# A change to a kernel

A Trainium2 kernel in raw Bass. Each change is traced through the code before it is run; then its result is given, and at the end why.

## The inputs

From the reference program:

~~~python
D_MODEL = 1024
BATCH = 1
SEQ = 512
DEPTH = 2
DEC_BATCH = 8
DEC_SEQ = 4
PAST_LEN = 2048
PAGE_SIZE = 128
N_MIXERS = 2
N_NSA = (DEPTH + 1) // 2
N_GDN = DEPTH // 2
MEM_LEN = 256
HEAD_DIM = 64
NSA_HEADS = 12
NSA_KV_HEADS = 2
NSA_GROUP = NSA_HEADS // NSA_KV_HEADS
NSA_WIDTH = NSA_HEADS * HEAD_DIM
NSA_KV_COLS = NSA_KV_HEADS * HEAD_DIM
CMP_STRIDE = 16
CMP_BLOCK = 2 * CMP_STRIDE
CMP_HIDDEN = 128
SLC_BLOCK = 64
SLC_TOPN = 16
WINDOW = 512
SLC_QBLOCK = 64
WIN_QBLOCK = 128
GDN_HEADS = 6
GDN_DK = 128
GDN_DV = 128
GDN_WIDTH = GDN_HEADS * GDN_DV
GDN_CONV = 4
GDN_CONV_CH = 2 * GDN_HEADS * GDN_DK + GDN_HEADS * GDN_DV
GDN_CHUNK = 64
XA_HEADS = 4
XA_DIM = 64
XA_WIDTH = XA_HEADS * XA_DIM
MIX_WIDTH = NSA_WIDTH + XA_WIDTH
NSA_MIX_IN = NSA_WIDTH + 6 * NSA_KV_COLS + 3 * NSA_HEADS
NSA_IN = NSA_MIX_IN + XA_WIDTH
GDN_MIX_IN = GDN_CONV_CH + GDN_WIDTH + 2 * GDN_HEADS
GDN_IN = GDN_MIX_IN + XA_WIDTH
D_FF = 4 * D_MODEL
NORM_EPS = 1e-6
L2_EPS = 1e-6
NEG_INF = -1e30
~~~

The reference program's inputs, by name, type and shape:

~~~text
x_prompt: float32 [1, 512, 1024]
x_sample: float32 [8, 4, 1024]
mem_prompt: float32 [1, 256, 1024]
cache_nsa_kv: float32 [160, 128, 1, 4, 2, 64]
cache_nsa_win: float32 [8, 1, 512, 2, 2, 64]
state_gdn_s: float32 [8, 1, 6, 128, 128]
state_gdn_conv: float32 [8, 1, 3, 2304]
cache_mem_kv: float32 [8, 2, 256, 2, 4, 64]
page_table: int32 [8, 16]
norm_mix_g: float32 [2, 1024]
norm_mem_g: float32 [2, 1024]
w_mem_kv: float32 [2, 1024, 512]
nsa_w_in: float32 [1, 1024, 1828]
cmp_pe_k: float32 [1, 32, 64]
cmp_w1_k: float32 [1, 32, 64, 128]
cmp_w2_k: float32 [1, 128, 64]
cmp_pe_v: float32 [1, 32, 64]
cmp_w1_v: float32 [1, 32, 64, 128]
cmp_w2_v: float32 [1, 128, 64]
gdn_w_in: float32 [1, 1024, 3340]
gdn_conv_w: float32 [1, 4, 2304]
gdn_a_log: float32 [1, 6]
gdn_dt_bias: float32 [1, 6]
gdn_norm_g: float32 [1, 128]
w_out: float32 [2, 1024, 1024]
norm_ffn_g: float32 [2, 1024]
w_up: float32 [2, 1024, 4096]
w_down: float32 [2, 4096, 1024]
final_norm_g: float32 [1024]
~~~

## The kernel

This version passes the check below. Parts that the changes do not touch are left out, as marked.

~~~python
from contextlib import ExitStack
import numpy as np
import concourse.bass as bass
from concourse import mybir
F32 = mybir.dt.float32
I32 = mybir.dt.int32
ALU = mybir.AluOpType
ACT = mybir.ActivationFunctionType
AX = mybir.AxisListType
P = 128
D = 1024
KT = D // P
TP, NS, DT = 512, 8, 4
TS = NS * DT
TT_ = TP + TS
HALF = TT_ // 2
MEM = 256
NKV, NG, HD = 2, 6, 64
NPAGE, PAGE = 16, 128
PAST = NPAGE * PAGE
NPHYS = (NS * NPAGE * 5 + 3) // 4
NCB = PAST // 16 - 1
# ... lines 23 to 25 left out
WIN = 512
# ... lines 27 to 30 left out
FFT = 4 * D // P
NSA_T, GDN_T = 15, 27
ROWS = 64
# ... lines 34 to 37 left out
        self.at, self.size = {}, 0
# ... lines 39 to 42 left out
COMMON = Table(("ident", P), ("ones", P), ("g_mix", 2, KT), ("g_mem", 2, KT), ("g_ffn", 2, KT), ("g_fin", KT),
# ... lines 44 to 46 left out
SAMPLE_T = Table(("b_slc", PAST), ("b_win", WIN), ("b_cmp", NCB), ("b_new", DT), ("same", ROWS), ("pick", NS, ROWS),
# ... lines 48 to 50 left out
def view(ap, *shape):
    if len(shape) < 2:
        return ap
    names = "abcd"[:len(shape)]
    return ap.rearrange(f"p ({' '.join(names)}) -> p {' '.join(names)}", **dict(zip(names[1:], shape[1:])))
# ... lines 56 to 69 left out
        self.eng, self.sem, self.n = eng, sem, 0
# ... lines 71 to 78 left out
def build(nc, x_in, mem_in, w_in, common_in, prompt_in, sample_in, gdn_in, pages_in, win_in, mcache_in, conv_in,
          state_in, table_in, y_out, kv_out, win_out, conv_out_p, conv_out_s, state_out_p, state_out_s, mem_out):
    with ExitStack() as ctx:
        sem = lambda name: ctx.enter_context(nc.semaphore(name))
        TOTAL = 53060
        sbuf = ctx.enter_context(nc.sbuf_tensor("sbuf", [P, TOTAL], F32))
        pages_sb = ctx.enter_context(nc.sbuf_tensor("page_table", [1, NS * NPAGE], I32))
        psum = ctx.enter_context(nc.psum_tensor("psum", [P, 8, 512], F32))
        bank = lambda b: psum[:, b, :]
        both = lambda j: psum[:, 2 * j:2 * j + 2, 0:HALF]
        halves_of = lambda ap: view(ap, 2, HALF)
        banks = lambda b, n: psum[:, b:b + n, :].rearrange("p a n -> p (a n)")
        top = Arena(sbuf, 0, TOTAL)
        _, C = top.table(COMMON)
        common_ap = sbuf[:, 0:COMMON.size]
        xT = top.take(KT, TT_)
        hT = top.take(KT, TT_)
        ring = [top.take(2048) for _ in range(4)]
# ... lines 97 to 104 left out
        mixT = hT
        a = rest()
        sq = a.take(2, TT_)
        rstd = a.take(TT_)
# ... lines 109 to 125 left out
        page = [view(sbuf[:, big0 + 8192 * s:big0 + 8192 * (s + 1)], NPAGE, 512) for s in range(2)]
# ... lines 127 to 147 left out
        kcp = a.take(2, NCP)
        vcp = a.take(P, rows=NCP)
        a = free()
        sample_ap, ST = a.table(SAMPLE_T)
        S_NEW, S_WIN, S_WNEW, S_CMP = PAST, PAST + DT, PAST + DT + WIN, PAST + 2 * DT + WIN
# ... lines 153 to 158 stand in the diff
        kc = a.take(2, P)
        vc = a.take(2, P, rows=NCB)
        vnew = a.take(2, P, rows=DT)
# ... lines 162 to 168 stand in the diff
        grt = a.take(36, rows=ROWS)
        sst = a.take(16, rows=ROWS)
        assert a.lo <= norm_end
        wcache = [ring[2][:, 1024 * s:1024 * (s + 1)] for s in range(2)]
        u = view(sbuf[:, pj0 + 8192 - FFT * TT_:pj0 + 8192], FFT, TT_)
# ... lines 174 to 176 left out
        mcache[1] = view(sbuf[:, pj0:pj0 + 8192], NS, 1024)
# ... lines 178 to 208 left out
        in_common, in_x, in_mem, in_table = sem("in_common"), sem("in_x"), sem("in_mem"), sem("in_table")
        in_prompt_t, in_sample_t, in_gdn_t = sem("in_prompt_t"), sem("in_sample_t"), sem("in_gdn_t")
        in_panel = [sem(f"in_panel{s}") for s in range(4)]
        in_cmp = [sem(f"in_cmp{s}") for s in range(2)]
        in_pages = [sem(f"in_pages{s}") for s in range(2)]
        in_mcache, in_mkv1, in_conv = sem("in_mcache"), sem("in_mkv1"), sem("in_conv")
        in_state = [sem(f"in_state{i}") for i in range(3)]
        stored, mem_stored = sem("stored"), sem("mem_stored")
        state_stored = [sem(f"state_stored{i}") for i in range(3)]
        chain_act, chain_dve = sem("chain_act"), sem("chain_dve")
        mem_sq, mem_ss, mem_std, memn_ready, memkv_ready = map(sem, ("mem_sq", "mem_ss", "mem_std", "memn_ready",
                                                                     "memkv_ready"))
        pe_out = sem("pe_out")
        act_out = sem("act_out")
        dve_out = sem("dve_out")
        u_ready = sem("u_ready")
        sq_ready, sq_used, ss_done, std_ready, h_ready = map(sem, ("sq_ready", "sq_used", "ss_done", "std_ready",
                                                                   "h_ready"))
        xs_ready, xm_ready, xp_ready, xt_done, xpt_ready, xo_done, mix_mem = map(
            sem, ("xs_ready", "xm_ready", "xp_ready", "xt_done", "xpt_ready", "xo_done", "mix_mem"))
        qm_ready, xmax_ready = sem("qm_ready"), sem("xmax_ready")
        vg_done, vg_ready, w1_used, pab_ready, phid_ready, pkv_done, pkv_ready = map(
            sem, ("vg_done", "vg_ready", "w1_used", "pab_ready", "phid_ready", "pkv_done", "pkv_ready"))
        xtp_ready, psum_ready, kcp_zeroed = sem("xtp_ready"), sem("psum_ready"), sem("kcp_zeroed")
        qs_ready, ps_done, ps_read, pmax_ready, pexp_ready, pp_ready = map(
            sem, ("qs_ready", "ps_done", "ps_read", "pmax_ready", "pexp_ready", "pp_ready"))
        pt_done, pt_ready, po_done, prompt_done = map(sem, ("pt_done", "pt_ready", "po_done", "prompt_done"))
        cab_ready, hsum_ready, hid_ready, kvc_done, kvc_ready = map(
            sem, ("cab_ready", "hsum_ready", "hid_ready", "kvc_done", "kvc_ready"))
        qb_ready, vnew_done, vnew_ready, sc_done, cmax_ready, cexp_ready, cp_ready, imp_done = map(
            sem, ("qb_ready", "vnew_done", "vnew_ready", "sc_done", "cmax_ready", "cexp_ready", "cp_ready",
# ... lines 240 to 245 stand in the diff
        cn_sq, cn_ss, cn_std, cn_rec, cn_bc, cn_ready = map(sem, ("cn_sq", "cn_ss", "cn_std", "cn_rec", "cn_bc",
                                                                  "cn_ready"))
        bex_ready, kv_done, vb_ready = map(sem, ("bex_ready", "kv_done", "vb_ready"))
        qs_done, qs_read = sem("qs_done"), sem("qs_read")
        ug_ready, gc_done, gc_ready, dexp_ready, kq_done, bm_ready, tr_done, tr_ready, trd_ready = map(
            sem, ("ug_ready", "gc_done", "gc_ready", "dexp_ready", "kq_done", "bm_ready", "tr_done",
                  "tr_ready", "trd_ready"))
        inv_pe, inv_act, inv_dve = [[sem(f"inv_{e}{x}") for x in range(2)] for e in ("pe", "act", "dve")]
        wt_done, nwt_ready, vn_done, vn_ready, oc_done, oc_ready, sup_mm, sup_done = map(
            sem, ("wt_done", "nwt_ready", "vn_done", "vn_ready", "oc_done", "oc_ready", "sup_mm", "sup_done"))
        wm_ready, vx_ready, snew_mm, snew_ready, vns_done, vns_ready = map(
            sem, ("wm_ready", "vx_ready", "snew_mm", "snew_ready", "vns_done", "vns_ready"))
# ... lines 258 to 278 left out
        evac_base = dict(nsa_in=0, up0=NSA_T, gdn_in=NSA_T + 32, up1=NSA_T + 32 + GDN_T,
                         out0=0, down0=8, out1=16, down1=24)
        def panel_uses(slot, i):
            return i // 4 + 1 - (1 if slot == 2 and i > wbase["window"] else 0)
        ident, ones = C["ident"], C["ones"]
        block = ctx.enter_context(nc.Block())
        @block.sync
        def _(sp):
            sp.dma_start(common_ap, common_in).then_inc(in_common, 16)
            sp.dma_start(memT, mem_in).then_inc(in_mem, 16)
            def panel(i):
                slot = i % 4
                if i >= 4:
                    f = free_at[i - 4]
                    if f == "w1":
                        sp.wait_ge(w1_used, NS + 1)
                    elif f == "window":
                        sp.wait_ge(seq_done, NS)
                        for b in range(2):
                            sp.wait_ge(win_stored[b], 16 * (NS // 2))
# ... lines 299 to 307 stand in the diff
            sp.wait_ge(mem_stored, 32)
            sp.dma_start(mcache[0], mcache_in[0].rearrange("s p n -> p s n")).then_inc(in_mcache, 16)
            for i in range(4, 14):
                panel(i)
            sp.wait_ge(in_table, 16)
            def pages(s, cols, landed):
                for p in range(NPAGE):
                    v = sp.value_load(pages_sb[0:1, s * NPAGE + p:s * NPAGE + p + 1], min_val=0, max_val=NPHYS - 1)
                    sp.dma_start(page[s % 2][:, p, cols], pages_in[bass.ds(v, 1), :, cols].rearrange("a p n -> (a p) n"))\
                        .then_inc(landed[s % 2], 16)
            def for_compression(s):
                if s >= 2:
                    sp.wait_ge(w1_used, s)
                pages(s, slice(0, 2 * P), in_cmp)
            def for_attention(s):
                if s >= 2:
                    sp.wait_ge(seq_done, s - 1)
                pages(s, slice(2 * P, 4 * P), in_pages)
                if s == 0:
                    sp.wait_ge(pe_out, 4 + NSA_T)
                if s >= 2:
                    sp.wait_ge(win_stored[s % 2], 16 * (s // 2))
                sp.dma_start(wcache[s % 2], win_in[s]).then_inc(in_pages[s % 2], 16)
            sp.wait_ge(mix_mem, 5)
            sp.dma_start(prompt_ap, prompt_in).then_inc(in_prompt_t, 16)
            for_compression(0)
            for_attention(0)
            sp.wait_ge(prompt_done, 24)
            sp.dma_start(sample_ap, sample_in).then_inc(in_sample_t, 16)
            for_compression(1)
            for s in range(1, NS):
                if s + 1 < NS:
# ... lines 340 to 345 stand in the diff
                    sp.wait_ge(dve_out, 16)
                    sp.dma_start(mcache[1], mcache_in[1].rearrange("s p n -> p s n")).then_inc(in_mcache, 16)
                    sp.dma_start(gdn_ap, gdn_in).then_inc(in_gdn_t, 16)
                    sp.dma_start(mkv[1], mem_out[1]).then_inc(in_mkv1, 16)
                    sp.dma_start(cbuf, conv_in).then_inc(in_conv, 16)
            for i in range(wbase["out1"], wbase["out1"] + 4):
                panel(i)
            for h in range(GH):
                if h == 0:
                    sp.wait_ge(conv_done, 19)
                    sp.wait_ge(mix_mem, 10)
                    sp.wait_ge(conv_stored, 32)
                if h >= 3:
                    sp.wait_ge(state_stored[h % 3], 16 * (h // 3))
                sp.dma_start(sg[h % 3], state_in[h]).then_inc(in_state[h % 3], 16)
# ... lines 361 to 363 left out
        def _(pool):
# ... lines 365 to 367 left out
            pool.wait_ge(act_out, 12)
            pool.dma_start(kv_out, proj[:, CK:WV + 1, :]).then_inc(stored, 16)
            for s in range(NS):
                pool.wait_ge(in_pages[s % 2], 16 * (NPAGE + 1) * (s // 2 + 1))
                pool.dma_start(win_out[s], wcache[s % 2]).then_inc(win_stored[s % 2], 16)
# ... lines 373 to 391 left out
        ident, ones = C["ident"], C["ones"]
        groups = lambda n: sum(m % 4 + 2 for m in range(n))
        def pe_nsa_prompt(pe):
# ... lines 395 to 440 left out
            def values(n):
                g, qt = n // 4, n % 4
                pe.wait_ge(pp_ready, n + 1)
                def turn(q):
                    pt = bank(5 + (groups(n) + q) % 2)
                    if groups(n) + q > 1:
                        pe.wait_ge(pt_ready, groups(n) + q - 1)
                    if q <= qt:
                        for r in range(4):
                            last = pe.transpose(pt[:, P * r:P * (r + 1)], s_sb[n % 3][:, r, P * q:P * (q + 1)], ident)
                    else:
                        for kv in range(NKV):
                            last = pe.transpose(pt[0:NCP, P * kv:P * (kv + 1)], scp[n % 3][:, kv, 0:NCP], ident)
                    last.then_inc(pt_done, 1)
# ... lines 455 to 476 left out
        def act_nsa_prompt(act, own):
# ... lines 478 to 489 left out
            for kind in range(2):
                act.wait_ge(psum_ready, kind + 1)
                f(phid[:, kind, :, 0:NCP], phid[:, kind, :, 0:NCP], ACT.Silu, bias=pebias[:, kind:kind + 1])\
# ... lines 493 to 495 left out
            for kv in range(NKV):
                r = slice(64 * kv, 64 * kv + 64)
                f(kcp[r, kv, :], bank(6)[r, 0:NCP], ACT.Copy)
            f(vcp, bank(7)[0:NCP, 0:P], ACT.Copy).then_inc(pkv_ready, 1)
            def queries(g):
# ... lines 501 to 516 stand in the diff
                if q <= n % 4:
                    f(ptp[(groups(n) + q) % 3].rearrange("p r q -> p (r q)"), pt, ACT.Copy).then_inc(pt_ready, 1)
                else:
# ... lines 520 to 531 stand in the diff
            tt, ts, stt = dve.tensor_tensor, dve.tensor_scalar, dve.scalar_tensor_tensor
            dve.memset(kcp, 0.0).then_inc(kcp_zeroed, 1)
            for kind in range(2):
                for kv in range(NKV):
                    src_ = proj[64 * kv:64 * kv + 64, CK + kind, 0:TP].rearrange("p (c l two) -> p two l c", two=2, l=8)
# ... lines 537 to 586 left out
        def pe_nsa_sample(pe):
            mm = pe.matmul
            w1 = [view(ring[kind], 16, P) for kind in range(2)]
            def compress(s, quarters):
                if 0 in quarters:
                    pe.wait_ge(in_cmp[s % 2], 16 * NPAGE * (s // 2 + 1))
                    if s:
                        pe.wait_ge(vnew_ready, s)
                        pe.wait_ge(kvc_ready, s)
                    else:
                        pe.wait_ge(prompt_done, 24)
                for quarter in quarters:
                    kind, half = quarter // 2, quarter % 2
                    for lp in range(8):
                        last = mm(bank(6 + kind)[:, 2 * P * half:2 * P * (half + 1)], w1[kind][:, 8 * half + lp, :],
                                  page[s % 2][:, :, P * kind + 16 * lp:P * kind + 16 * lp + 16],
                                  start=lp == 0, stop=lp == 7)
                if 3 in quarters:
                    last.then_inc(w1_used, 1)
# ... lines 606 to 621 left out
            def scores(s):
# ... lines 623 to 626 left out
                pg, kn = page[s % 2], slice(TP + DT * s, TP + DT * (s + 1))
                for j in range(4):
                    mm(bank(j)[0:ROWS, :], qb, pg[:, 4 * j:4 * j + 4, 256:384], start=True, stop=True)
                mm(bank(4)[0:ROWS, :], qb, wcache[s % 2][:, 0:WIN], start=True, stop=True)
                mm(bank(5)[0:ROWS, 0:DT], qb, proj[:, SK, kn], start=True, stop=True)
                mm(bank(5)[0:ROWS, DT:2 * DT], qb, proj[:, WK, kn], start=True, stop=True)
                mm(bank(5)[0:ROWS, 16:16 + NCB], qb, kc[:, s % 2, 0:NCB], start=True, stop=True).then_inc(sc_done, 1)
            def importance(s):
# ... lines 635 to 676 stand in the diff
            def halves(s):
                act.wait_ge(w1_used, s + 2)
                for kind in range(2):
                    if s:
                        act.wait_ge(hsum_ready, 2 * s)
                    for half in range(2):
                        last = f(cab[:, kind, half, :].rearrange("p (k g c) -> p k g c", k=2, g=NPAGE),
                                 bank(6 + kind)[:, 2 * P * half:2 * P * (half + 1)]
                                 .rearrange("p (g k c) -> p k g c", k=2, g=NPAGE), ACT.Copy)
                last.then_inc(cab_ready, 1)
            def hidden(s):
                if s:
                    act.wait_ge(kvc_done, s)
                for kind in range(2):
                    act.wait_ge(hsum_ready, 2 * s + kind + 1)
                    last = f(chid[:, kind, :, 0:NCB],
                             cab[:, kind, 0, :].rearrange("p (k c) -> p k c", k=2)[:, :, 0:NCB], ACT.Silu,
                             bias=pebias[:, kind:kind + 1])
# ... lines 695 to 697 left out
                f(vc[:, s % 2, :], bank(6)[0:NCB, P:2 * P], ACT.Copy).then_inc(kvc_ready, 1)
            halves(0)
            hidden(0)
            for s in range(NS):
                act.wait_ge(vnew_done, s + 1)
                if s:
                    act.wait_ge(seq_done, s)
                f(vnew.rearrange("p b c -> p (b c)"), bank(7)[0:DT, 0:2 * P], ACT.Copy)
                f(grt, bank(7)[0:ROWS, 256:292], ACT.Copy).then_inc(vnew_ready, 1)
# ... lines 707 to 726 stand in the diff
            tt, ts = dve.tensor_tensor, dve.tensor_scalar
            dve.wait_ge(in_sample_t, 16)
            own(dve.memset(qb, 0.0))
            own(dve.memset(sel, 0.0))
            def queries(s):
                if s:
                    dve.wait_ge(sc_done, s)
                kn = slice(TP + DT * s, TP + DT * (s + 1))
                for kv in range(NKV):
                    r = slice(64 * kv, 64 * kv + 64)
                    ts(qb[r, 32 * kv:32 * kv + 24].rearrange("p (g t) -> p g t", g=NG), proj[r, Q0:Q0 + NG, kn],
                       HD ** -0.5, None, ALU.mult)
                dve.tensor_copy(vst[:, 0, :], proj[:, SV, kn])
                dve.tensor_copy(vst[:, 1, :], proj[:, WV, kn]).then_inc(qb_ready, 1)
            def half_sum(s):
                dve.wait_ge(cab_ready, s + 1)
                for kind in range(2):
                    h = [cab[:, kind, i, :].rearrange("p (k c) -> p k c", k=2) for i in range(2)]
                    tt(h[0][:, :, 0:NCB], h[0][:, :, 0:NCB], h[1][:, :, 1:NCB + 1], ALU.add).then_inc(hsum_ready, 1)
            queries(0)
            half_sum(0)
            for s in range(NS):
                cmp_ = ssc[:, S_CMP:S_CMP + NCB]
                dve.wait_ge(sc_done, s + 1)
                tt(ssc[:, S_NEW:S_NEW + DT], bank(5)[0:ROWS, 0:DT], ST["b_new"][0:ROWS, :], ALU.add)
# ... lines 752 to 772 stand in the diff
                own(tt(eq, eq, ST["lower"][0:ROWS, :, :], ALU.mult))
# ... lines 774 to 792 stand in the diff
                for kv in range(NKV):
                    r = slice(64 * kv, 64 * kv + 64)
                    last = dve.tensor_copy(mixT[r, 0:NG, TP + DT * s:TP + DT * (s + 1)],
                                           bank(0)[r, 32 * kv:32 * kv + 24].rearrange("p (g t) -> p g t", g=NG))
                last.then_inc(seq_done, 1)
        CHUNKS = [(P, slice(P * i, P * (i + 1)), 3, 3) for i in range(4)] + [(TS, slice(TP, TT_), 1, 0)]
        HALVES = ((0, 3), (3, 6))
# ... lines 800 to 803 left out
        def row_sums(pe, first, tiles):
            for c in range(tiles):
                pe.wait_ge(cn_sq, first + c + 1)
# ... lines 807 to 812 left out
        def spread_rows(pe, first, tiles, turn):
            pe.wait_ge(cn_rec, turn)
            for c in range(tiles):
                if c >= 2:
                    pe.wait_ge(cn_ready, first + c - 1)
# ... lines 818 to 971 left out
        def row_roots(act, first, tiles, scale):
            act.wait_ge(cn_ss, first + tiles)
            act.activation(rinv[0:2 * tiles, :], bank(7)[0:2 * tiles, 0:HALF], ACT.Sqrt,
                           bias=C["eps"][0:2 * tiles, :], scale=scale).then_inc(cn_std, 1)
# ... lines 976 to 1039 left out
        def dve_convolution(dve, own):
            tt, ts, stt = dve.tensor_tensor, dve.tensor_scalar, dve.scalar_tensor_tensor
# ... lines 1042 to 1071 left out
        def dve_gdn(dve, own):
            tt, ts, stt = dve.tensor_tensor, dve.tensor_scalar, dve.scalar_tensor_tensor
# ... lines 1074 to 1098 left out
            for ci, (R, cols, squares, merges) in enumerate(CHUNKS):
# ... lines 1100 to 1103 left out
                half = lambda t, x: t[0:R, HALVES[x][0]:HALVES[x][1], 0:R]
# ... lines 1105 to 1139 left out
                def add(t, pair, x):
# ... lines 1141 to 1178 left out
                for h in range(GH):
# ... lines 1180 to 1185 left out
                    tt(sg[h % 3], sg[h % 3], view(banks(6, 2), NS, P), ALU.add).then_inc(snew_ready, 1)
# ... lines 1187 to 1192 left out
            for c in range(6):
                dve.wait_ge(cn_bc, 12 + c + 1)
                x = halves_of(mixT[:, c, :])
                own(stt(out=x, in0=x, scalar=C["g_o"], in1=both(c % 2), op0=ALU.mult, op1=ALU.mult))
                tt(mixT[:, c, :], mixT[:, c, :], gproj[:, GZ + c, :], ALU.mult).then_inc(cn_ready, 1)
# ... lines 1198 to 1204 stand in the diff
                def tile(i, j, t):
                    if not isinstance(t, int) or t >= 2:
                        pe.wait_ge(evac, eb + t - 1)
                    for k in range(ktiles):
                        hp = j // 2 if ktiles == KT else 2 * j + k // 16
                        slot = (wb + hp) % 4
                        if (ktiles == KT and j % 2 == 0 and k == 0) or (ktiles != KT and k % 16 == 0):
                            pe.wait_ge(in_panel[slot], 16 * (panel_uses(slot, wb + hp) + i))
                        if ktiles == KT:
# ... lines 1214 to 1243 stand in the diff
                    wk, wv = view(ring[2 * l], KT, MEM), view(ring[2 * l + 1], KT, MEM)
                    for hp in range(2):
                        for k in range(KT):
                            last = mm(bank(1 + 2 * l)[:, MEM * hp:MEM * (hp + 1)], wk[:, k, P * hp:P * (hp + 1)],
                                      memn[:, l, k, :], start=k == 0, stop=k == KT - 1)
                    last.then_inc(pe_out, 1)
                    pe.wait_ge(in_panel[2 * l + 1], 16)
                    for m in range(2):
                        for k in range(KT):
                            last = mm(bank(2 + 2 * l)[:, MEM * m:MEM * (m + 1)], memn[:, l, k, P * m:P * (m + 1)],
                                      wv[:, k, :], start=k == 0, stop=k == KT - 1)
                    last.then_inc(pe_out, 1)
            def memory_attention(l):
# ... lines 1257 to 1260 left out
                pe.wait_ge(act_out, (NSA_T, NSA_T + 32 + GDN_T)[l])
# ... lines 1262 to 1315 left out
                if l:
                    row_sums(pe, 0, 12)
                for n in range(5):
                    if n < 2:
                        scores(n + 2)
# ... lines 1321 to 1352 stand in the diff
            f = act.activation
# ... lines 1354 to 1369 stand in the diff
                    f(gproj[:, t - 2, 0:TP], cacc[:, t % 2, :], ACT.Silu).then_inc(conv_done, 1)
                if t == 22:
                    act.wait_ge(conv_acc, 19)
                    f(gproj[:, 0:18, TP:TT_], sacc.rearrange("p c s t -> p c (s t)"), ACT.Silu).then_inc(conv_done, 1)
                if t == GZ + GH:
                    act.wait_ge(act_out, evac_base["gdn_in"] + GZ + GH)
# ... lines 1376 to 1378 left out
            def copy_out(name, dst, after=lambda t: None):
                for t in range(TILES[name]):
                    act.wait_ge(pe_out, obase[name] + t + 1)
                    f(halves_of(dst[:, t, :]), both(t % 2), ACT.Copy).then_inc(act_out, 1)
                    after(t)
            def up_out(l):
                with act.Fori(0, 16) as i:
                    for j in range(2):
                        dst = u[:, bass.ds(2 * i + j, 1), :].rearrange("p a n -> p (a n)")
                        act.wait_ge(pe_out, obase[f"up{l}"] + 1 + j + 2 * i)
                        act.nop(nofuse=True)
                        f(halves_of(dst), both(j), ACT.Relu).then_inc(act_out, 1)
# ... lines 1391 to 1402 stand in the diff
                        f((mkv0, mkv1_tmp)[l][:, 512 * half:512 * (half + 1)], bank(1 + 2 * l + half), ACT.Copy)\
                            .then_inc(memkv_ready, 1)
            def memory_attention(l):
                b = mb[l]
                def exps(n):
                    heads = 4 if n < 4 else 1
                    act.wait_ge(xmax_ready, 5 * l + n + 1)
                    if n >= 2:
                        act.wait_ge(xt_done, 5 * l + n - 1)
                    for r in range(heads):
                        last = f(b["sm"][n % 2][:, r, :], bank(2 * (n % 2) + r // 2)[:, MEM * (r % 2):MEM * (r % 2 + 1)]
                                 if n < 4 else bank(0)[:, 0:MEM], ACT.Exp, scale=HD ** -0.5,
                                 bias=b["stat"][:, n % 2, r:r + 1], accum_out=b["stat"][:, n % 2, 4 + r:5 + r])
                    last.then_inc(xs_ready, 1)
                def turned(n):
# ... lines 1418 to 1423 left out
                    for m in range(2):
                        last = f(b["pt"][n % 2][:, m, 0:heads, :].rearrange("p r q -> p (r q)"),
                                 bank(4 + m)[:, 0:P * heads], ACT.Copy)
                    last.then_inc(xpt_ready, 1)
                exps(0)
                for n in range(5):
# ... lines 1430 to 1437 stand in the diff
            act_nsa_sample(act, own)
            norm(1)
            up_out(0)
            norm(2)
            copy_out("gdn_in", gproj, convolved)
# ... lines 1443 to 1452 left out
        def _(dve):
            own = Chain(dve, chain_dve)
            tt, ts, stt = dve.tensor_tensor, dve.tensor_scalar, dve.scalar_tensor_tensor
            def norm(n, gain):
                dve.wait_ge(std_ready, n + 1)
                own(dve.reciprocal(rstd, rstd))
                for k in range(KT):
                    stt(out=hT[:, k, :], in0=xT[:, k, :], scalar=gain[:, k:k + 1], in1=rstd, op0=ALU.mult,
                        op1=ALU.mult).then_inc(h_ready, 1)
# ... lines 1462 to 1466 left out
            def memory_kv():
                dve.wait_ge(mem_std, 1)
                own(dve.reciprocal(rstdm, rstdm))
                for l in range(2):
                    for k in range(KT):
                        stt(out=memn[:, l, k, :], in0=memT[:, k, :], scalar=C["g_mem"][:, l, k:k + 1], in1=rstdm,
                            op0=ALU.mult, op1=ALU.mult).then_inc(memn_ready, 1)
            def memory_attention(l):
# ... lines 1475 to 1478 left out
                for hp in range(2):
                    for hh in range(2):
                        r = slice(64 * hh, 64 * hh + 64)
                        dst = b["qm"][r, :].rearrange("p (s c) -> p s c", s=NS)
                        at = P * hp + 8 * hp + 4 * hh
# ... lines 1484 to 1539 left out
def constants():
# ... lines 1541 to 1556 left out
    kv, g, t = row // 32, row % 32 // 4, row % 4
    real = g < NG
    sl = np.where(real, slopes[np.minimum(6 * kv + g, 11)], 0).astype(f)[:, None]
    def rows(a):
# ... lines 1561 to 1590 left out
def kernel(**inputs):
# ... lines 1592 to 1615 left out
    nsa_in = np.concatenate([heads(w[:, 0:768]), w[:, 768:1536], w[:, 1572:1828], gates], 1)
# ... lines 1617 to 1619 left out
    out0 = np.concatenate([heads(wo[0][:768].T).T, wo[0][768:]], 0)
# ... lines 1621 to 1624 left out
    kv = a["cache_nsa_kv"][:, :, 0]
# ... lines 1626 to 1628 left out
    win = np.concatenate([wn[:, :, 0].reshape(NS, WIN, P).transpose(0, 2, 1),
# ... lines 1630 to 1668 left out
~~~

## The check

Each version is built for the chip and then run in the instruction-level simulator with its race detector on. The run must end, and the outputs must be finite and agree with the reference within bounds. A version can fail by a data race, a semaphore race, a deadlock, NaN or inf, wrong values, a read of memory that it has not written, or a refusal by the build. The simulator fills memory that was never written with NaN and refuses most reads of bytes that still belong to an earlier tile.

## Change 1, to the kernel above

~~~diff
--- before.py
+++ after.py
@@ -153,6 +153,7 @@
         ssc = a.take(S_CMP + NCB + 1, rows=ROWS)
         pts = a.take(20, ROWS)
         ptcs = a.take(ROWS, rows=NCB)
+        rank = ring[3][0:ROWS, :]
         cab = a.take(2, 2, 2 * P)
         a.lo = work0
         chid = a.take(2, 2, P)
@@ -162,7 +163,7 @@
         ptn = a.take(2, ROWS, rows=DT)
         imp = a.take(NSLC, rows=ROWS)
         sel = a.take(NSLC, rows=ROWS)
-        impc = ssc[:, 1800:1800 + P]
+        impc = rank[:, 1800:1800 + P]
         qb = a.take(ROWS)
         vst = a.take(2, DT)
         gr = a.take(3, rows=ROWS)
@@ -240,6 +241,7 @@
                   "imp_done"))
         smax_ready, sexp_ready, sp_ready, spt_done, spt_ready, so_done, seq_done = map(
             sem, ("smax_ready", "sexp_ready", "sp_ready", "spt_done", "spt_ready", "so_done", "seq_done"))
+        wmax_ready, wexp_ready, slc_biased = map(sem, ("wmax_ready", "wexp_ready", "slc_biased"))
         win_stored = [sem("win_stored0"), sem("win_stored1")]
         conv_acc, conv_done, couts_ready, conv_stored = map(sem, ("conv_acc", "conv_done", "couts_ready", "conv_stored"))
         ba_done, ban_ready, gate_pre, gat_ready = map(sem, ("ba_done", "ban_ready", "gate_pre", "gat_ready"))
@@ -299,9 +301,10 @@
                     else:
                         sp.wait_ge(pe_out, f)
                 sp.dma_start(ring[slot], w_in[src[i]]).then_inc(in_panel[slot], 16)
-            for i in range(4):
+            panel(0)
+            sp.dma_start(xT, x_in).then_inc(in_x, 16)
+            for i in range(1, 4):
                 panel(i)
-            sp.dma_start(xT, x_in).then_inc(in_x, 16)
             sp.dma_start(pages_sb[:, :], table_in).then_inc(in_table, 16)
             sp.wait_ge(memn_ready, 2 * KT)
             sp.wait_ge(pe_out, 4)
@@ -340,6 +343,8 @@
                     for_compression(s + 1)
                 for_attention(s)
             for i in range(15, wbase["gdn_in"] + 14):
+                if i == 15:
+                    sp.wait_ge(smax_ready, NS)
                 panel(i)
                 if i == wbase["gdn_in"] + 3:
                     sp.wait_ge(pe_out, obase["gdn_in"])
@@ -501,16 +506,17 @@
                 if g >= 2:
                     act.wait_ge(ps_done, 4 * (g - 1))
                 f(qs[:, g % 2, :], proj[:, Q0 + g, 0:TP], ACT.Copy, scale=HD ** -0.5).then_inc(qs_ready, 1)
-            def exps(n):
+            def exps(n, rows):
                 nk, st = P * (n % 4 + 1), stp[:, n % 3, :]
                 act.wait_ge(pmax_ready, n + 1)
-                for r in range(4):
+                for r in rows:
                     f(s_sb[n % 3][:, r, 0:nk], s_sb[n % 3][:, r, 0:nk], ACT.Exp, bias=st[:, r:r + 1],
                       accum_out=st[:, 8 + r:9 + r])
-                for kv in range(NKV):
+                for kv in range(NKV if 3 in rows else 0):
                     last = f(scp[n % 3][:, kv, 0:NCP], scp[n % 3][:, kv, 0:NCP], ACT.Exp, bias=st[:, 4 + kv:5 + kv],
                              accum_out=st[:, 12 + kv:13 + kv])
-                last.then_inc(pexp_ready, 1)
+                if 3 in rows:
+                    last.then_inc(pexp_ready, 1)
             def turned(n, q):
                 pt = bank(5 + (groups(n) + q) % 2)
                 act.wait_ge(pt_done, groups(n) + q + 1)
@@ -520,12 +526,14 @@
                     f(ptc.rearrange("p r q -> p (r q)"), pt[0:NCP, 0:2 * P], ACT.Copy).then_inc(pt_ready, 1)
             queries(0)
             queries(1)
-            exps(0)
+            exps(0, range(4))
             for n in range(24):
                 for q in range(n % 4 + 2):
                     turned(n, q)
-                    if q == 0 and n < 23:
-                        exps(n + 1)
+                    if n < 23 and n % 4 == 0 and q == 1:
+                        exps(n + 1, range(4))
+                    elif n < 23 and q in (1, 2):
+                        exps(n + 1, range(2 * q - 2, 2 * q))
                     if q == 1 and n % 4 == 2 and n // 4 + 2 < NG:
                         queries(n // 4 + 2)
         def dve_nsa_prompt(dve, own):
@@ -635,42 +643,56 @@
                 pe.wait_ge(cp_ready, s + 1)
                 mm(bank(5)[0:ROWS, 0:NCB], ST["same"][0:ROWS, :], ssc[:, S_CMP:S_CMP + NCB], start=True, stop=True)\
                     .then_inc(imp_done, 1)
+            def turn(s, to, at, n):
+                for j in range(n):
+                    last = pe.transpose(to[:, ROWS * j:ROWS * (j + 1)], ssc[:, at + P * j:at + P * (j + 1)],
+                                        ident[0:ROWS, 0:ROWS])
+                return last
+            def turn_window(s):
+                pe.wait_ge(slc_biased, s + 1)
+                turn(s, bank(3), S_WIN, 4)
+                pe.transpose(bank(3)[0:DT, 4 * ROWS:5 * ROWS], ssc[:, S_WNEW:S_WNEW + DT], ident[0:ROWS, 0:ROWS])\
+                    .then_inc(spt_done, 1)
+            o = bank(0)[:, 0:ROWS]
+            def window_values(s):
+                pe.wait_ge(spt_ready, 4 * s + 1)
+                for j in range(4):
+                    mm(o, wcache[s % 2][:, WIN + P * j:WIN + P * (j + 1)], pts[:, 16 + j, :], start=j == 0, stop=False)
+                mm(o, vnew[:, 1, :], ptn[:, 1, :], start=False, stop=False)
             def values(s):
                 pe.wait_ge(sp_ready, s + 1)
-                for b in range(3):
-                    for j in range(8 if b < 2 else 4):
-                        at = P * (8 * b + j) if b < 2 else S_WIN + P * j
-                        last = pe.transpose(bank(1 + b)[:, ROWS * j:ROWS * (j + 1)], ssc[:, at:at + P],
-                                            ident[0:ROWS, 0:ROWS])
-                    last.then_inc(spt_done, 1)
+                for b in range(2):
+                    turn(s, bank(1 + b), 8 * P * b, 8).then_inc(spt_done, 1)
                 pe.transpose(bank(4)[0:NCB, 0:ROWS], ssc[:, S_CMP:S_CMP + NCB], ident[0:ROWS, 0:ROWS])
-                pe.transpose(bank(4)[0:DT, 64:128], ssc[:, S_NEW:S_NEW + DT], ident[0:ROWS, 0:ROWS])
-                pe.transpose(bank(4)[0:DT, 128:192], ssc[:, S_WNEW:S_WNEW + DT], ident[0:ROWS, 0:ROWS])\
+                pe.transpose(bank(4)[0:DT, 64:128], ssc[:, S_NEW:S_NEW + DT], ident[0:ROWS, 0:ROWS])\
                     .then_inc(spt_done, 1)
-                o = bank(0)[:, 0:ROWS]
-                for j in range(20):
-                    if j in (0, 8, 16):
-                        pe.wait_ge(spt_ready, 4 * s + j // 8 + 1)
-                    lhs = page[s % 2][:, j, 384:512] if j < 16 else wcache[s % 2][:, WIN + P * (j - 16):WIN + P * (j - 15)]
-                    mm(o, lhs, pts[:, j, :], start=j == 0, stop=False)
+                for j in range(16):
+                    if j in (0, 8):
+                        pe.wait_ge(spt_ready, 4 * s + j // 8 + 2)
+                    mm(o, page[s % 2][:, j, 384:512], pts[:, j, :], start=False, stop=False)
                 pe.wait_ge(spt_ready, 4 * s + 4)
                 mm(o, vc[:, s % 2, :], ptcs, start=False, stop=False)
-                for br in range(2):
-                    last = mm(o, vnew[:, br, :], ptn[:, br, :], start=False, stop=br == 1)
-                last.then_inc(so_done, 1)
+                mm(o, vnew[:, 0, :], ptn[:, 0, :], start=False, stop=True).then_inc(so_done, 1)
             pe.wait_ge(in_sample_t, 16)
             compress(0, (0, 1, 2, 3))
             compressed(0)
             for s in range(NS):
+                more = s < NS - 1
                 new_rows(s)
                 scores(s)
-                if s < NS - 1:
+                if more:
                     compress(s + 1, (0,))
                 importance(s)
-                if s < NS - 1:
-                    compress(s + 1, (1, 2, 3))
+                if more:
+                    compress(s + 1, (1,))
+                turn_window(s)
+                if more:
+                    compress(s + 1, (2,))
+                window_values(s)
+                if more:
+                    compress(s + 1, (3,))
                 values(s)
-                if s < NS - 1:
+                if more:
                     compressed(s + 1)
         def act_nsa_sample(act, own):
             f = act.activation
@@ -707,20 +729,24 @@
                 act.wait_ge(cmax_ready, s + 1)
                 cmp_ = ssc[:, S_CMP:S_CMP + NCB]
                 f(cmp_, cmp_, ACT.Exp, bias=sst[:, 0:1], accum_out=sst[:, 1:2]).then_inc(cexp_ready, 1)
+                w = ssc[:, S_WIN:S_WIN + WIN + DT]
+                act.wait_ge(wmax_ready, s + 1)
+                f(w, w, ACT.Exp, bias=sst[:, 4:5], accum_out=sst[:, 6:7]).then_inc(wexp_ready, 1)
+                act.wait_ge(spt_done, 4 * s + 1)
+                f(pts[:, 16:20, :].rearrange("p j r -> p (j r)"), bank(3)[:, 0:4 * ROWS], ACT.Copy)
+                f(ptn[:, 1, :], bank(3)[0:DT, 4 * ROWS:5 * ROWS], ACT.Copy).then_inc(spt_ready, 1)
                 act.wait_ge(smax_ready, s + 1)
-                f(ssc[:, 0:PAST + DT], ssc[:, 0:PAST + DT], ACT.Exp, bias=sst[:, 3:4], accum_out=sst[:, 5:6])
-                w = ssc[:, S_WIN:S_WIN + WIN + DT]
-                f(w, w, ACT.Exp, bias=sst[:, 4:5], accum_out=sst[:, 6:7]).then_inc(sexp_ready, 1)
+                f(ssc[:, 0:PAST + DT], ssc[:, 0:PAST + DT], ACT.Exp, bias=sst[:, 3:4], accum_out=sst[:, 5:6])\
+                    .then_inc(sexp_ready, 1)
                 if s < NS - 1:
                     halves(s + 1)
-                for b in range(3):
-                    n = 8 if b < 2 else 4
-                    act.wait_ge(spt_done, 4 * s + b + 1)
-                    f(pts[:, 8 * b:8 * b + n, :].rearrange("p j r -> p (j r)"), bank(1 + b)[:, 0:ROWS * n], ACT.Copy)\
+                for b in range(2):
+                    act.wait_ge(spt_done, 4 * s + b + 2)
+                    f(pts[:, 8 * b:8 * b + 8, :].rearrange("p j r -> p (j r)"), bank(1 + b), ACT.Copy)\
                         .then_inc(spt_ready, 1)
                 act.wait_ge(spt_done, 4 * s + 4)
                 f(ptcs, bank(4)[0:NCB, 0:ROWS], ACT.Copy)
-                f(ptn.rearrange("p b r -> p (b r)"), bank(4)[0:DT, 64:192], ACT.Copy).then_inc(spt_ready, 1)
+                f(ptn[:, 0, :], bank(4)[0:DT, 64:128], ACT.Copy).then_inc(spt_ready, 1)
                 if s < NS - 1:
                     hidden(s + 1)
         def dve_nsa_sample(dve, own):
@@ -752,21 +778,29 @@
                 tt(ssc[:, S_WNEW:S_WNEW + DT], bank(5)[0:ROWS, DT:2 * DT], ST["b_new"][0:ROWS, :], ALU.add)
                 own(tt(cmp_, bank(5)[0:ROWS, 16:16 + NCB], ST["b_cmp"][0:ROWS, :], ALU.add))
                 dve.tensor_reduce(sst[:, 0:1], cmp_, AX.X, ALU.max, negate=True).then_inc(cmax_ready, 1)
-                if s < NS - 1:
-                    queries(s + 1)
+                win = ssc[:, S_WIN:S_WIN + WIN + DT]
+                own(tt(win[:, 0:WIN], bank(4)[0:ROWS, :], ST["b_win"][0:ROWS, :], ALU.add))
+                dve.tensor_reduce(sst[:, 4:5], win, AX.X, ALU.max, negate=True).then_inc(wmax_ready, 1)
+                dve.wait_ge(cexp_ready, s + 1)
+                own(dve.reciprocal(sst[:, 2:3], sst[:, 1:2]))
+                ts(cmp_, cmp_, sst[:, 2:3], None, ALU.mult).then_inc(cp_ready, 1)
                 dve.wait_ge(vnew_ready, s + 1)
                 own(tt(grt, grt, ST["head"][0:ROWS, :], ALU.mult))
                 own(dve.tensor_reduce(gr, grt.rearrange("p (g b k) -> p b g k", g=NG, b=3), AX.XY, ALU.add))
-                dve.wait_ge(cexp_ready, s + 1)
-                own(dve.reciprocal(sst[:, 2:3], sst[:, 1:2]))
-                ts(cmp_, cmp_, sst[:, 2:3], None, ALU.mult).then_inc(cp_ready, 1)
+                dve.wait_ge(wexp_ready, s + 1)
+                own(dve.reciprocal(sst[:, 9:10], sst[:, 6:7]))
+                own(tt(sst[:, 9:10], sst[:, 9:10], gr[:, 1:2], ALU.mult))
+                ts(win, win, sst[:, 9:10], None, ALU.mult)
+                tt(ssc[:, 0:PAST], banks(0, 4)[0:ROWS, :], ST["b_slc"][0:ROWS, :], ALU.add).then_inc(slc_biased, 1)
+                if s < NS - 1:
+                    queries(s + 1)
                 dve.wait_ge(imp_done, s + 1)
                 dve.memset(impc[:, NCB:P], 0.0)
                 own(dve.tensor_copy(impc[:, 0:NCB], bank(5)[0:ROWS, 0:NCB]))
                 own(dve.tensor_reduce(imp, view(impc, NSLC, 4), AX.X, ALU.add))
                 own(tt(imp[:, 1:NSLC], imp[:, 1:NSLC], view(impc, NSLC, 4)[:, 0:NSLC - 1, 3], ALU.add))
                 c = NSLC - 2
-                gt, eq = view(ssc[:, 0:c * c], c, c), view(ssc[:, c * c:2 * c * c], c, c)
+                gt, eq = view(rank[:, 0:c * c], c, c), view(rank[:, c * c:2 * c * c], c, c)
                 each, other = bcast(imp[:, 1:1 + c], ROWS, c, c), imp[:, 1:1 + c].unsqueeze(1).to_broadcast([ROWS, c, c])
                 tt(gt, other, each, ALU.is_gt)
                 own(tt(eq, other, each, ALU.is_equal))
@@ -774,19 +808,15 @@
                 own(tt(gt, gt, eq, ALU.add))
                 own(dve.tensor_reduce(sel[:, 1:1 + c], gt, AX.X, ALU.add))
                 own(ts(sel[:, 1:1 + c], sel[:, 1:1 + c], float(TOPN - 3), NEG, ALU.is_ge, ALU.mult))
-                own(tt(ssc[:, 0:PAST], banks(0, 4)[0:ROWS, :], ST["b_slc"][0:ROWS, :], ALU.add))
-                tt(ssc[:, S_WIN:S_WIN + WIN], bank(4)[0:ROWS, :], ST["b_win"][0:ROWS, :], ALU.add)
                 past = view(ssc[:, 0:PAST], NSLC, 64)
                 own(tt(past, past, bcast(sel, ROWS, NSLC, 64), ALU.add))
-                dve.tensor_reduce(sst[:, 3:4], ssc[:, 0:PAST + DT], AX.X, ALU.max, negate=True)
-                dve.tensor_reduce(sst[:, 4:5], ssc[:, S_WIN:S_WIN + WIN + DT], AX.X, ALU.max, negate=True)\
+                dve.tensor_reduce(sst[:, 3:4], ssc[:, 0:PAST + DT], AX.X, ALU.max, negate=True)\
                     .then_inc(smax_ready, 1)
+                ts(cmp_, cmp_, gr[:, 2:3], None, ALU.mult)
                 dve.wait_ge(sexp_ready, s + 1)
-                own(dve.reciprocal(sst[:, 8:10], sst[:, 5:7]))
-                own(tt(sst[:, 8:10], sst[:, 8:10], gr[:, 0:2], ALU.mult))
-                ts(ssc[:, 0:PAST + DT], ssc[:, 0:PAST + DT], sst[:, 8:9], None, ALU.mult)
-                ts(ssc[:, S_WIN:S_WIN + WIN + DT], ssc[:, S_WIN:S_WIN + WIN + DT], sst[:, 9:10], None, ALU.mult)
-                ts(cmp_, cmp_, gr[:, 2:3], None, ALU.mult).then_inc(sp_ready, 1)
+                own(dve.reciprocal(sst[:, 8:9], sst[:, 5:6]))
+                own(tt(sst[:, 8:9], sst[:, 8:9], gr[:, 0:1], ALU.mult))
+                ts(ssc[:, 0:PAST + DT], ssc[:, 0:PAST + DT], sst[:, 8:9], None, ALU.mult).then_inc(sp_ready, 1)
                 if s < NS - 1:
                     half_sum(s + 1)
                 dve.wait_ge(so_done, s + 1)
@@ -1198,7 +1228,14 @@
         @block.tensor
         def _(pe):
             mm = pe.matmul
-            def gemm(name, ktiles, rhs):
+            def square_sums(n, k, at=None):
+                at = k if at is None else at
+                pe.wait_ge(sq_ready, at + n * KT + 1)
+                for half in range(2):
+                    last = mm(both(3)[:, half, :], ones, halves_of(sq[:, k % 2, :])[:, half, :],
+                              start=k == 0, stop=k == KT - 1)
+                last.then_inc(sq_used, 1)
+            def gemm(name, ktiles, rhs, inputs=None, norm=None):
                 wb, tiles, eb = wbase[name], TILES[name], evac_base[name]
                 evac = act_out if name in ("nsa_in", "up0", "gdn_in", "up1") else dve_out
                 per = 8 if ktiles == KT else 2
@@ -1214,30 +1251,37 @@
                             lhs = view(ring[slot], KT, 256)[:, k, P * (j % 2):P * (j % 2 + 1)]
                         else:
                             lhs = view(ring[slot], 16, P)[:, k % 16, :]
+                        if inputs and j == 0:
+                            pe.wait_ge(inputs[0], inputs[1] + k + 1)
                         for half in range(2):
                             last = mm(both(j % 2)[:, half, :], lhs, halves_of(rhs[:, k, :])[:, half, :],
                                       start=k == 0, stop=k == ktiles - 1)
                     last.then_inc(pe_out, 1)
+                first = 1 if norm else 0
                 trips = tiles // per if tiles >= 2 * per else 0
+                for t in range(per * first if trips else 0):
+                    tile(0, t, t)
+                    if t:
+                        square_sums(norm, t - 1)
                 if trips:
-                    with pe.Fori(0, trips) as i:
+                    with pe.Fori(first, trips) as i:
                         for j in range(per):
                             tile(i, j, i * per + j)
+                            if norm:
+                                square_sums(norm, (j - 1) % 2 + 2, i * per + j - 1)
                 for t in range(trips * per, tiles):
                     tile(t // per, t % per, t)
-            def norm(n):
-                for k in range(KT):
-                    pe.wait_ge(sq_ready, n * KT + k + 1)
-                    for half in range(2):
-                        last = mm(both(0)[:, half, :], ones, halves_of(sq[:, k % 2, :])[:, half, :],
-                                  start=k == 0, stop=k == KT - 1)
-                    last.then_inc(sq_used, 1)
-            def memory_kv():
+                    if norm and t:
+                        square_sums(norm, t - 1)
+                if norm:
+                    square_sums(norm, KT - 1)
+            def memory_sums():
                 pe.wait_ge(in_common, 16)
                 pe.wait_ge(mem_sq, KT)
                 for k in range(KT):
                     last = mm(bank(0)[:, 0:MEM], ones, sqm[:, k, :], start=k == 0, stop=k == KT - 1)
                 last.then_inc(mem_ss, 1)
+            def memory_kv():
                 for l in range(2):
                     pe.wait_ge(memn_ready, KT * (l + 1))
                     pe.wait_ge(in_panel[2 * l], 16)
@@ -1321,32 +1365,24 @@
                     elif n == 2:
                         sample_scores()
                     values(n)
+            memory_sums()
+            for k in range(KT):
+                square_sums(0, k)
             memory_kv()
-            norm(0)
-            pe.wait_ge(h_ready, KT)
-            gemm("nsa_in", KT, hT)
+            gemm("nsa_in", KT, hT, inputs=(h_ready, 0))
             memory_attention(0)
             pe_nsa_prompt(pe)
             pe_nsa_sample(pe)
             pe.wait_ge(seq_done, NS)
-            gemm("out0", KT, mixT)
-            norm(1)
-            pe.wait_ge(h_ready, 2 * KT)
-            gemm("up0", KT, hT)
-            pe.wait_ge(u_ready, FFT)
-            gemm("down0", FFT, u)
-            norm(2)
-            pe.wait_ge(h_ready, 3 * KT)
-            gemm("gdn_in", KT, hT)
+            gemm("out0", KT, mixT, norm=1)
+            gemm("up0", KT, hT, inputs=(h_ready, KT))
+            gemm("down0", FFT, u, inputs=(u_ready, 0), norm=2)
+            gemm("gdn_in", KT, hT, inputs=(h_ready, 2 * KT))
             memory_attention(1)
             pe_gdn(pe)
-            gemm("out1", KT, mixT)
-            norm(3)
-            pe.wait_ge(h_ready, 4 * KT)
-            gemm("up1", KT, hT)
-            pe.wait_ge(u_ready, 2 * FFT)
-            gemm("down1", FFT, u)
-            norm(4)
+            gemm("out1", KT, mixT, norm=3)
+            gemm("up1", KT, hT, inputs=(h_ready, 3 * KT))
+            gemm("down1", FFT, u, inputs=(u_ready, FFT), norm=4)
         @block.scalar
         def _(act):
             own = Chain(act, chain_act)
@@ -1354,16 +1390,16 @@
             def norm(n):
                 if n == 0:
                     act.wait_ge(in_x, 16)
-                else:
-                    act.wait_ge(dve_out, 8 * n)
                 for k in range(KT):
+                    if n:
+                        act.wait_ge(dve_out, 8 * (n - 1) + k + 1)
                     if n or k >= 2:
                         act.wait_ge(sq_used, n * KT + k - 1)
                     f(sq[:, k % 2, :], xT[:, k, :], ACT.Square).then_inc(sq_ready, 1)
                 act.wait_ge(sq_used, (n + 1) * KT)
                 if n:
                     act.wait_ge(h_ready, n * KT)
-                f(halves_of(rstd), both(0), ACT.Sqrt, bias=C["eps"], scale=1.0 / D).then_inc(std_ready, 1)
+                f(halves_of(rstd), both(3), ACT.Sqrt, bias=C["eps"], scale=1.0 / D).then_inc(std_ready, 1)
             def convolved(t):
                 if 2 <= t < 20:
                     act.wait_ge(conv_acc, t - 1)
@@ -1391,12 +1427,13 @@
                         act.wait_ge(act_out, evac_base[f"up{l}"] + 1 + j + 2 * i)
                         act.nop(nofuse=True)
                         f(dst, dst, ACT.Square).then_inc(u_ready, 1)
-            def memory_kv():
+            def memory_norm():
                 act.wait_ge(in_mem, 16)
                 for k in range(KT):
                     f(sqm[:, k, :], memT[:, k, :], ACT.Square).then_inc(mem_sq, 1)
                 act.wait_ge(mem_ss, 1)
                 f(rstdm, bank(0)[:, 0:MEM], ACT.Sqrt, bias=C["eps"], scale=1.0 / D).then_inc(mem_std, 1)
+            def memory_kv():
                 for l in range(2):
                     for half in range(2):
                         act.wait_ge(pe_out, 2 * l + half + 1)
@@ -1430,8 +1467,9 @@
                     if n < 4:
                         exps(n + 1)
                     turned(n)
+            memory_norm()
+            norm(0)
             memory_kv()
-            norm(0)
             copy_out("nsa_in", proj)
             memory_attention(0)
             act_nsa_prompt(act, own)
~~~

### Trace

1. The diff, in order.
 - `rank = ring[3][0:ROWS, :]`; `impc`, `gt` and `eq` move from `ssc` to `rank`.
 - Three semaphores are added: `wmax_ready`, `wexp_ready`, `slc_biased`.
 - SP: the `xT` load moves after panel 0, and panel 15 gains `sp.wait_ge(smax_ready, NS)`.
 - ACT prompt: `exps(n, rows)` is split between two turns.
 - PE sample: the window transposes (bank 3) and the window values (bank 0) run early; ACT and DVE follow, with new `spt_done`/`spt_ready` numbering.
 - PE gemm: `square_sums` on `both(3)` (banks 6, 7) replaces `norm` on `both(0)`; `inputs` replaces the whole-operand waits; `Fori(first, trips)`.
 - Startup: `memory_sums`, the sums of norm 0, then `memory_kv`. On ACT: `memory_norm`, `norm(0)`, `memory_kv`.
 - ACT `norm` waits `dve_out` per tile.

2. `rank`: NSLC is 32, since `past` is 2048 wide in blocks of 64. So c = 30, `gt` and `eq` take 1800 columns, and `impc` takes 1800 to 1928, inside 2048. Does ring slot 3 hold something live? Panels 3, 7, 11 and 15 use it. Panel 11 is read by PE in `nsa_in`, before the `imp_done` that DVE awaits. Panel 15 waits `smax_ready` 8, which follows the last `gt` read through `own`. Nothing behind `smax_ready` needs panel 15. `impc[:, NCB:P]` is memset before the reduction reads it. Closed.

3. Prompt `exps`: for n%4 = 0, q runs over 0 and 1, and q = 1 does all rows. For n%4 = 1, q = 1 does rows 0, 1 and q = 2 does rows 2, 3. For n%4 = 3, q = 1 and 2 do the same. `pexp_ready` rises once per n, with rows 3 and `scp`. Every row is covered once; the full PE score order is in omitted lines.

4. Sample window, s = 0. DVE biases the window from bank 4 and raises `wmax_ready`. ACT exponentiates and raises `wexp_ready`. DVE scales it, then reads banks 0 to 3 in the `b_slc` add, which raises `slc_biased`. PE `turn_window` waits `slc_biased` 1 and writes bank 3 columns 0 to 320, after DVE's read. `spt_done` is then 1, ACT copies, `spt_ready` is 1, and `window_values` starts bank 0, whose scores DVE has already read.
 Later `spt_done` 2, 3, 4 and `spt_ready` 2, 3, 4 match `4 * s + j // 8 + 2` and `4 * s + 4`. At s = 7 the values are 29 to 32.
 Could the engines lock? DVE gives `cp_ready` before waiting `wexp_ready`, and ACT needs only `wmax_ready` for that. PE gives `imp_done` before waiting `slc_biased`. No cycle.

5. Sample reuse. Does the open sum in bank 0 survive `compress` quarter 3? That writes banks 6 and 7, and the transposes go to 1, 2 and 4. The PSUM page's `first_mm` clears only its own bank, so it survives. `pts[:, 16:20]` for s+1 is written after ACT waits `seq_done` s+1. The gate scaling of `cmp_` follows DVE's `imp_done` wait, so PE has read it. `queries(s + 1)` waits `sc_done` s+1. Closed.

6. Startup. `nsa_in` tile 0 writes banks 0 and 1, while bank 1 held memory keys that ACT now copies after `norm(0)`. `h_ready` no longer covers that copy. However, panel 4 is issued after `sp.wait_ge(mem_stored, 32)`. The store's own wait is left out, but a store of the evacuated rows supports the order. Placement of `sqm`/`memn` against `sq`/`hT` is also left out.

7. `square_sums` in `out0`: tiles 8 < 16, so trips = 0. After t = 1 comes k = 0, after t = 7 comes k = 6, and k = 7 ends the group. In `down0`: per = 2, trips = 4. t = 0, 1 are unrolled, with k = 0 after t = 1. At i = 1, j = 0: k = 3 and at = 1, buffer 1. At j = 1: k = 2 and at = 2, buffer 0. At i = 3: at = 5, 6. The tail is k = 7 with stop. Parities, start and stop are right. ACT's `sq_used` wait of `n * KT + k - 1` protects the two buffers, and the `h_ready` wait protects `rstd`. Whether `sq` overlaps `u`, now read at the same time in `down0`, is in omitted lines.

8. PSUM reuse at each gemm boundary, because `tile` waits for evacuation only when `t >= 2`.
 - `out0` to `up0`: `h_ready` KT+1 follows all eight sums, hence all eight `dve_out`. Closed.
 - `down0` to `gdn_in`: the same. Closed.
 - `up0` to `down0`: the removed wait was `pe.wait_ge(u_ready, FFT)`, covering all 32 evacuations. What now holds `down0` tile 0 at k = 0? `pe.wait_ge(inputs[0], inputs[1] + k + 1)` is `u_ready >= 1`, met by tile 0 of `up0`.

9. Does another wait cover the last even tile? `up0` tile 30 lies in `both(0)`. Tile 31 waits `evac` at eb + 30, meaning tiles 0 to 29 are copied. Tile 30's Relu, which makes act_out eb + 31, is awaited by nobody on PE. `down0` tile 0 has t = 0, so it has no evacuation wait. Its panel waits only on the DMA, whose slot is freed by a `pe_out` count or similar in the printed `panel`, not by ACT.
 So the k = 0 matmul with `start=True` writes banks 0 and 1 while ACT's `f(halves_of(dst), both(j), ACT.Relu)` of tile 30 may still read them. The `u_ready >= 31` wait at k = 30 comes after the overwrite. PE program order does not help, since the reader is ACT.
 In real timing ACT may finish during tile 31, so the values may come out right, but no semaphore orders the two. The PSUM page says to guard by bank × quadrant, and that two engines in one bank at once raise an error.

10. The other half: `down0` tile 1 in `both(1)` follows tile 0's k = 31 wait of `u_ready` 32, so `up0` tile 31 is copied by then. Only banks 0 and 1 are exposed. `up1` to `down1` repeats it with `(u_ready, FFT)`: the first wait is 33, and tile 30's copy again goes uncovered.

11. Weighing: the sample reordering, `rank` and the square sums close. The remaining fault is the dropped full `u_ready` wait, which leaves a PSUM write-after-read at the `up0`/`down0` join unordered. The forecast is a data race on bank 0 or 1 between PE and ACT. What could let it through is a detector that credits increments which had merely happened by the time of the wait.

Verdict before the run: it fails with a data race (chance of passing: 36 in 100).

### Result

The version failed with a data race.

~~~text
PsumBankConflict: PSUM bank conflict (core 0): PE WRITE(psum) and the earlier Activation READ(psum) both use PSUM bank 0, partitions 0-31, and nothing orders them: the earlier instruction is Activation instruction #532 and engine PE is only synchronized with Activation instructions through #530.
Prior Instruction I-10535 : ACT Activation out=[dt.float32@sbuf_set:R[Activation_tmp_10533][[53060, 128], [1, 544]]] in=[dt.float32@psum_set:[[4096, 128], [512, 2], [1, 272]], 0, 1, 0] func=ActivationFunctionType.Relu  update:S[act_out]++1
Current Instruction I-7023 :  PE Matmult wait:S[u_ready]>=1 out=[dt.float32@psum_set:[[4096, 128], [1, 272]]] in=[dt.float32@sbuf_set+24670:[[53060, 128], [1, 272]], dt.float32@sbuf_set+15454:[[53060, 128], [1, 128]]] start_tensor_calc=True stop_tensor_calc=False tile_size=(128, 128) tile_position=(0, 0) 
~~~

## Trying a fix

Step 9 found it. PE I-7023, the starting matmul of `down0` tile 0, waits only `u_ready` >= 1. ACT I-10535 is the Relu still reading bank 0 for `up0` tile 30, #532 against #530. Only `act_out` at base plus 31 orders it; `up1` to `down1` needs the same.

~~~diff
--- before.py
+++ after.py
@@ -1377,4 +1377,5 @@
             gemm("out0", KT, mixT, norm=1)
             gemm("up0", KT, hT, inputs=(h_ready, KT))
+            pe.wait_ge(act_out, evac_base["up0"] + FFT - 1)
             gemm("down0", FFT, u, inputs=(u_ready, 0), norm=2)
             gemm("gdn_in", KT, hT, inputs=(h_ready, 2 * KT))
@@ -1383,4 +1384,5 @@
             gemm("out1", KT, mixT, norm=3)
             gemm("up1", KT, hT, inputs=(h_ready, 3 * KT))
+            pe.wait_ge(act_out, evac_base["up1"] + FFT - 1)
             gemm("down1", FFT, u, inputs=(u_ready, FFT), norm=4)
         @block.scalar
~~~

Each wait counts 31 Relu reads after its base, so tile 30 has left banks 0 and 1 before PE starts. Tile 1 is covered by `u_ready` 32 or 64. ACT needs only `pe_out` increments already issued, so no deadlock arises, and the last squares may still overlap. The risk is a hidden later fault: `sq` placement against `u`, likely disjoint, or the omitted gated-delta part before `out1` with its new use of banks 6 and 7. Chance of passing: 86 in 100.

The patched version passed the check.

The run confirms that the two waits clear the fault at `down0`, and it met none at `down1`, though neither was tested alone; the patched version was not run on a chip. This cures the race by holding `k = 0`, and the matmuls behind it in PE's order, until tile 30's Relu is done; the Squares of tiles 30 and 31 may still overlap. "Only `act_out` at base plus 31 orders it" is false: `u_ready` 31 (63 for `up1`) would too. The placement of `sq` was guessed at left-out lines.

## Why change 1 failed

The deciding rule is the PSUM page's in the Trainium skill: guard by bank × quadrant. Before the change, `pe.wait_ge(u_ready, FFT)` held `down0` until every tile was squared, and so until every Relu had left PSUM. The page says that the chip does not arbitrate: colliding accesses raise `PSUM_COLLISION` and can give wrong data.

The trace in hindsight. The verdict was right, and steps 8 and 9 decided it.

Three statements are false as written, and only the first touches the fault. Step 9: "is awaited by nobody on PE". At k = 30 of `down0` tile 0 PE waits `u_ready` >= 31, which follows tile 30's Relu; that is too late, as the same step goes on to say. Step 5: compress quarter 3 "writes banks 6 and 7". Quarter 3 has kind 1 and half 1, so it writes only bank 7; the conclusion that bank 0 survives holds. Step 8: `tile` waits "only when `t >= 2`". The condition is `not isinstance(t, int) or t >= 2`, so tiles inside a `Fori` wait at every index; `down0` tiles 0 and 1 are unrolled and do skip the wait.

Step 10's `down1` case is the same gap, and the patched version closes it as well. Its claim that tile 1 is covered by `u_ready` 32 holds.

Step 6 (`mem_stored`, `sqm` placement) and step 7 (`sq` against `u`) rested on left-out lines. The patched version keeps those lines, and the check raised no fault there; the failing run alone does not settle them.

To carry over. When one wait for a whole operand is split into per-tile waits, check whether the old wait also guarded PSUM evacuation by another engine: the first tiles of the next gemm, which skip the evacuation wait, need the previous gemm's last tiles in the same banks to be read out first.
